# A change to a kernel

A Trainium2 kernel in raw Bass. Each change is traced through the code before it is run; then its result is given, and at the end why.

## The inputs

From the reference program:

~~~python
D_MODEL = 1024
BATCH = 1
SEQ = 256
DEPTH = 1
CHUNK = 64
N_META = 16
META_PAD = (CHUNK - N_META % CHUNK) % CHUNK
RMS_EPS = 1e-6
GLA_HEADS = 4
GLA_DK = D_MODEL // 8
GLA_DV = D_MODEL // 4
GLA_GATE_RANK = 16
GLA_GATE_NORM = 16.0
GLA_QK = GLA_HEADS * GLA_DK
GLA_VW = GLA_HEADS * GLA_DV
SSD_D_INNER = 2 * D_MODEL
SSD_HEADDIM = 64
SSD_HEADS = SSD_D_INNER // SSD_HEADDIM
SSD_GROUPS = 4
SSD_HPG = SSD_HEADS // SSD_GROUPS
SSD_STATE = 128
SSD_CONV = 4
SSD_BC = SSD_GROUPS * SSD_STATE
SSD_XBC = SSD_D_INNER + 2 * SSD_BC
PEER_HEADS = 8
PEER_N_KEYS = 128
PEER_N_EXPERTS = PEER_N_KEYS * PEER_N_KEYS
PEER_KEY_DIM = 256
PEER_HALF = PEER_KEY_DIM // 2
PEER_TOPK = 16
PEER_BLOCK = 256
IN_SPLITS = (GLA_QK, GLA_QK, GLA_VW, GLA_VW, GLA_GATE_RANK, SSD_D_INNER, SSD_XBC, SSD_HEADS, D_MODEL, D_MODEL)
IN_WIDTH = GLA_QK * 2 + GLA_VW * 2 + GLA_GATE_RANK + SSD_D_INNER + SSD_XBC + SSD_HEADS + 2 * D_MODEL
DEPTH_2 = 2
N_A_LAYERS = DEPTH_2 // 2
RET_HEADS = 4
def setup_inputs(seed=0):
    out = dict(first_inputs(seed))
    for name, value in second_inputs(seed + 1).items():
        if name != "x":
            out[name + "_2"] = value
    return out
def setup_inputs(seed=0):
    import zlib
    import numpy as np
    out = dict(_drawn_inputs(seed))
    spreads = {}
    factors = {'ret_norm_post_2': 3.301, 'kv_norm_2': 4.5, 'sb_norm_pre_2': 4.268, 'sb_norm_post_2': 4.96}
    for name, (base, spread) in spreads.items():
        noise = np.random.default_rng([zlib.crc32(name.encode()), seed]).standard_normal(out[name].shape)
        drawn = base * np.exp(spread * noise) if base else spread * noise
        out[name] = __import__('jax').numpy.asarray(drawn.astype(out[name].dtype))
    for name, factor in factors.items():
        out[name] = (out[name] * factor).astype(out[name].dtype)
    return out
~~~

## The kernel

This version passes the check below. Parts that the changes do not touch are left out, as marked.

~~~python
import math
from contextlib import ExitStack
import numpy as np
import concourse.bass as bass
from concourse import mybir
F32 = mybir.dt.float32
F32R = mybir.dt.float32r
U32 = mybir.dt.uint32
ALU = mybir.AluOpType
ACT = mybir.ActivationFunctionType
AX = mybir.AxisListType
D = 1024
NM = 16
TX = 256
T = NM + TX
NTOP = 16
EPS = 1e-6
CH = 1024
NR = 4
NS = 5
AHEAD = 4
XW = 8 * T + 8 * TX
# ... lines 23 to 25 left out
P_LNMIX, P_BGATE, P_GLAN, P_CONVW, P_CONVB, P_DTB, P_ALOG, P_SSDN = 0, 8, 12, 14, 110, 134, 135, 136
# ... lines 27 to 35 left out
    at = [8240, 5136]
# ... lines 37 to 66 left out
PEER_END = next(n for n, c in enumerate(chunk_plan()) if c[1] == "ret_w_in_2")
# ... lines 68 to 79 left out
        self.sem, self.count, self.at = sem, 0, {}
    def up(self, *names):
        self.count += 1
        for name in names:
            self.at[name] = self.count
        return self.sem, 1
    def of(self, *names):
        return self.sem, max(self.at[name] for name in names)
    def now(self):
        return self.sem, self.count
class Counted(Signal):
    def of(self, *names):
        return self.sem, max(self.at.get(name, 1) for name in names)
# ... lines 93 to 100 left out
    def wait_ge(self, sem, value):
        if self.seen.get(sem.name, 0) < value:
            self.seen[sem.name] = value
            self.engine.wait_ge(sem, value)
# ... lines 105 to 109 left out
        for step in self.steps:
# ... lines 111 to 114 left out
def order_of_work():
    done = set()
    at = {"split": 0, "next": 0, "limit": PEER_END, "bank": 0, "steps": 1, "banks": (0, 1, 2, 3)}
# ... lines 118 to 152 left out
    def stream_T(what, consumers, evict, kt=8, ready=None):
# ... lines 154 to 174 left out
    def stream_N(what, blocks, kt, evict, ready=None):
# ... lines 176 to 354 left out
    gates, xs = [("gate", f) for f in range(16)], [("x", f) for f in range(16)]
    yield from stream_T("gx", [(xs if which else gates).pop(0) for which in GATES_XS], gate_or_x)
    yield from silu()
    yield from until(("oT", 1, 1))
    yield from stream_T("ya", range(8), plain("ya"))
# ... lines 360 to 380 left out
    last = Strand(y_side(3))
    yield from last.go()
    sides.append(last)
# ... lines 384 to 387 left out
    def mix_side():
        for f in range(4):
            while ("yb", f) not in done:
# ... lines 391 to 393 left out
    def yb(f, i, b):
        yield say("yb_add", f, i, b)
        done.add(("yb", f))
# ... lines 397 to 401 left out
    yield from stream_T("yb", range(8), yb, kt=16, ready=y_ready)
# ... lines 403 to 450 left out
    def unit_used(u):
        last = PEER_END - 1
        return ("used", last - (last - u) % NS) in done
    def slot_free(j):
# ... lines 455 to 460 left out
        if j < TILES + NS:
            return all(unit_used((2 * (j - TILES) + n) % NS) for n in range(2))
        return ("used", PEER_END - 1) in done
    def gather(m):
# ... lines 465 to 467 left out
        j = min(names, key=lambda j: holds.get(j, -1))
        before = holds.get(j)
        slot_of[m], holds[j] = j, m
        return say("gather", m, j, before)
    def peer_side():
# ... lines 473 to 497 left out
        for m in range(256):
            yield say("dot", m)
            group.append(m)
            if m_next == 256 and m >= LAST_WIDE + 3 and m % 2:
                if not fenced:
                    fenced = True
                    yield say("fence", max(x for x, j in slot_of.items() if TILES <= j < TILES + NS))
# ... lines 505 to 529 left out
            if m == LAST_WIDE + 1:
                tile = Strand(finish_tile(0, max(x for x, j in slot_of.items() if j >= TILES + NS)))
# ... lines 532 to 553 left out
    tile = Strand(finish_tile(1, max(x for x, j in slot_of.items() if j >= TILES + NS)))
# ... lines 555 to 628 left out
    def key(f, i, b):
        yield say("key", f, i, b)
# ... lines 631 to 633 left out
    yield from stream_T("key", range(8), key)
    yield from side_all()
    def sb_side():
# ... lines 637 to 642 left out
        gate = Strand(gating())
# ... lines 644 to 651 left out
        for h in range(8):
            def step():
                if h > 4:
                    yield from gate.go()
# ... lines 656 to 676 left out
        for f in range(12):
            while ("sb_gate", f // 2) not in done:
                yield from gate.go()
# ... lines 680 to 683 left out
        while not gate.over:
            yield from gate.go()
            if not gate.over:
# ... lines 687 to 709 left out
def build(nc, stream, par, rows, con1, con2, xin, meta, subk, peer_uv, out):
    ctx = ExitStack()
    with ctx:
# ... lines 713 to 716 left out
        raw = [sb(f"raw{i}", [128, CH]) for i in range(NR)]
        SLAB = sb("SLAB", [128, 2 * NS * CH + 2 * XW])
        slab_at = nc.sbuf_base - 4 * (2 * NS * CH + 2 * XW)
        def in_slab(name, at, n):
# ... lines 721 to 728 stand in the diff
        AR = sb("AR", [128, ARENA])
        ARR = nc.alloc_sbuf_tensor_at("ARR", [128, ARENA], F32R, offset=nc.sbuf_base - 4 * ARENA)
        ps = [ctx.enter_context(nc.psum_tensor(f"ps{i}", [128, 512], F32)) for i in range(8)]
# ... lines 732 to 735 left out
        def place(name, at, n):
            assert at + n <= ARENA, name
            return AR[:, at:at + n]
# ... lines 739 to 749 left out
        GG = place("GG", 7120, 4 * T).rearrange("p (h t) -> p h t", h=4)
# ... lines 751 to 769 left out
        GA = place("GA", 7120, 2048).rearrange("p (f t) -> p f t", f=8)
        GB = place("GB", 9168, 2048).rearrange("p (f t) -> p f t", f=8)
# ... lines 772 to 775 left out
        CBM = place("CBM", 19408, 512).rearrange("p (b i t) -> p b i t", b=2, i=2)
        M = place("M", 2768, 4096).rearrange("p (b i r t) -> p b i r t", b=2, i=2, r=8)
# ... lines 778 to 783 stand in the diff
        GW = place("GW", 2048, 1024)
        SUBK = place("SUBK", 6144, 2048)
# ... lines 786 to 803 left out
        slots += [SLAB[:, 2 * NS * CH + XW * j + high:2 * NS * CH + XW * j + high + 2048] for j in range(2)]
        slots += [SUBK]
        slots += [SLAB[:, 2048 * j:2048 * j + 2048] for j in range(NS)]
        slots += [SLAB[:, 2 * NS * CH + XW * j:2 * NS * CH + XW * j + 2048] for j in range(2)]
        spare = [(AR, 4096), (AR, 5120), (AR, 20992), (AR, 22016), (AR, 23040), (AR, 24064), (AR, 14848),
                 (SLAB, 2 * NS * CH + high), (SLAB, 2 * NS * CH + high + CH),
                 (SLAB, 2 * NS * CH + XW + high), (SLAB, 2 * NS * CH + XW + high + CH)]
        extra = {i: buf[:, at:at + CH] for i, (buf, at) in zip(EXTRA, spare)}
# ... lines 812 to 827 left out
        KS = place("KS", 4608, 2048).rearrange("p (f t) -> p f t", f=8)
# ... lines 829 to 834 left out
        y_at = [8 * T + TX * f if f < 8 else TX * (f - 8) for f in range(16)]
# ... lines 836 to 838 left out
        RH, SR = SM[:, 20:22], SM[:, 120:122]
# ... lines 840 to 845 left out
        W, X = slice(0, 32), slice(16, T)
        dx, de, dn, ds_, dq, dp = (dts[W, j, :] for j in range(6))
        def wide_home(which, f):
            if which == "ret":
                return XH, XL, ret_at[f]
            return (XH, XL, TX * f) if f < 8 else (*wide_spare, TX * (f - 8))
# ... lines 852 to 869 left out
        def tensor_program(pe, hi, lo, prod, side, act, dve, pool):
# ... lines 871 to 873 left out
            def triple(o, sh, sl, mh, ml, first, last):
                pe.matmul(o, sh, mh, start=first, stop=False)
                pe.matmul(o, sh, ml, start=False, stop=False)
                return pe.matmul(o, sl, mh, start=False, stop=last)
# ... lines 878 to 880 left out
            def features(key, at, stride=TX, xh=XH, xl=XL):
                offset = at if isinstance(at, list) else [at + stride * k for k in range(16)]
                return lambda k, t0, n: (xh[:, offset[k] + t0:offset[k] + t0 + n], xl[:, offset[k] + t0:offset[k] + t0 + n], dve.of((key, k)))
            def from_wide(k, t0, n):
                xh, xl, c = wide_home("sb", k)
                return xh[:, c + t0:c + t0 + n], xl[:, c + t0:c + t0 + n], dve.of(("sb_x", k))
            x = features("turn_x", 0, T)
            moving = {"qkv": x, "g": x, "conv": x, "gx": x, "z": x, "ya": features("o_x", 8 * T), "yb": features("yT", y_at),
                      "out": features("mix", 0, TX, MXH, MXL), "pq": features("h_turn", 0), "rope": features("tile_turn", 0),
# ... lines 890 to 895 stand in the diff
                    return (NM, TX) if 5 <= n < 9 else (0, T)
                if what == "conv":
                    return 0, T
                if what == "gx":
                    return (0, T) if GATES_XS[i - LAST["bc"] - 1] else (NM, TX)
                return 0, TX
            for step, *at in order_of_work():
                if step == "turn_x":
                    k, = at
                    b, f = 4 + k % 4, slice(k * 128, k * 128 + 128)
                    on.wait_ge(*pool.of(("scale", k // 2)))
                    on.wait_ge(*dve.of(("scale", k // 2)))
                    on.wait_ge(*act.of(("scale", k // 2)))
# ... lines 909 to 914 left out
                elif step == "T":
                    what, i, b, k, last, ends = at
                    t0, n = columns_of(what, i)
                    xh, xl, ready = moving[what](k, t0, n)
                    ws = slice(k % 8 * 128, k % 8 * 128 + 128)
                    if k % 8 == 0:
                        on.wait_ge(*lo.of(i))
# ... lines 922 to 928 stand in the diff
                    what, i, b, tt, k, last, ends = at
                    xh, xl, ready = moving[what](k, 128 * tt + (NM if what in ("g", "z") else 0), 128)
                    ws = slice(k % 2 * 512, k % 2 * 512 + 512)
# ... lines 932 to 935 left out
                    m = triple(ps[b][:, :], xh, xl, whi[i % NS][:, ws], wlo[i % NS][:, ws], k == 0, last)
                    if ends:
                        m.then_inc(*prod.up((i, tt)))
# ... lines 939 to 941 left out
                elif step == "gate_sums":
                    on.wait_ge(*act.of("small"))
                    for h in range(4):
                        b = 4 + h
                        bank(b)
                        pe.matmul(ps[b][:, 0:T], PAR[32:48, P_GATE2 + h * 128:P_GATE2 + h * 128 + 128], SMT[32:48, :], start=True,
                                  stop=True).then_inc(*side.up(("gate", h)))
                        free[b] = dve.of(("gate", h))
# ... lines 950 to 963 left out
                elif step == "nat":
                    i, = at
                    c0 = (16, 144, 0)[i]
                    for g in range(3 if i != 1 else 2):
# ... lines 968 to 976 left out
                        m.then_inc(*side.up(("nat", i, g)))
                        free[b] = dve.of(("nat", i, g)) if g == 1 else act.of(("nat", i, g))
                elif step == "gla_state":
# ... lines 980 to 982 left out
                    on.wait_ge(*act.of(("nat", 1, 0)))
                    on.wait_ge(*dve.of(("nat", 1, 1)))
# ... lines 985 to 1027 left out
                elif step == "conv":
                    f, i, b = at
# ... lines 1030 to 1036 stand in the diff
                    on.wait_ge(*act.of(("silu", 19)))
                    bank(b)
# ... lines 1039 to 1082 left out
                elif step == "ssd_y":
# ... lines 1084 to 1087 left out
                        m = pe.matmul(ps[4][:, 64 * r:64 * r + 64], M[:, g % 2, i, r, :], XD[:, i, 64 * r:64 * r + 64], start=True, stop=True)
                    m.then_inc(*side.up(("ssd_y", g, i)))
# ... lines 1090 to 1096 stand in the diff
                elif step == "yT":
                    f, = at
# ... lines 1099 to 1101 left out
                    pe.matmul(ps[b][:, 0:128], Y[:, 0, c], DY[:, g % 2, 0, :], start=True, stop=True)
                    pe.matmul(ps[b][:, 128:256], Y[:, 1, c], DY[:, g % 2, 1, :], start=True, stop=True).then_inc(*side.up(("yT", f)))
# ... lines 1104 to 1110 stand in the diff
                elif step == "h_turn":
                    k, = at
# ... lines 1113 to 1229 left out
                elif step == "sb_feature":
                    k, b = at
# ... lines 1232 to 1238 stand in the diff
                    for i in range(2):
# ... lines 1240 to 1251 left out
                elif step == "sb_scores":
# ... lines 1253 to 1256 left out
                    pe.matmul(ps[b][:, 0:256], KS[:, h, 0:128], QS[:, h, :], start=True, stop=True)
                    bank(b + 1)
                    pe.matmul(ps[b + 1][:, 0:128], KS[:, h, 128:256], QS[:, h, 128:256], start=True,
# ... lines 1260 to 1280 left out
        def scalar_program(a, hi, lo, prod, side, act, dve, pool):
# ... lines 1282 to 1286 left out
            for step, *at in order_of_work():
# ... lines 1288 to 1296 left out
                elif step == "scale":
# ... lines 1298 to 1300 left out
                    a.activation(HX[:, 1, f], HX[:, 1, f], ACT.Copy, scale=ss[:, 1:2]).then_inc(*act.up(("scale", c)))
                elif step == "split":
# ... lines 1303 to 1307 left out
                    if i >= NS:
                        on.wait_ge(*prod.of((i - NS, 1)))
# ... lines 1310 to 1312 left out
                    a.activation(whi[i % NS][:, :], src, ACT.Copy).then_inc(*hi.up(i))
                elif step == "fence":
                    fence = side.of(("sum", at[0]))
                elif step == "turn_x":
# ... lines 1317 to 1319 left out
                    a.activation(XH[:, k * T:k * T + T], ps[4 + k % 4][:, 0:T], ACT.Copy, scale=par_(P_LNMIX + k)).then_inc(*act.up(("turn_x", k)))
                elif step == "qkv":
                    c, i, b = at
                    n = int(c[1:]) if c != "small" else 0
                    on.wait_ge(*prod.of((i, 1)))
                    if c == "small":
                        a.copy(SMT[:, :], ps[b][:, 0:T]).then_inc(*act.up(c))
                    elif c[0] == "k":
                        a.copy(kT[:, n, :], ps[b][:, 0:T]).then_inc(*act.up(c))
                    elif c[0] == "q":
                        a.mul(qT[:, n, :], ps[b][:, 0:TX], 128.0 ** -0.5).then_inc(*act.up(c))
                    else:
                        a.copy(vT[:, n, :], ps[b][:, 0:T]).then_inc(*act.up(c))
                elif step == "gate_soft":
                    on.wait_ge(*dve.of("gate_abs"))
                    a.activation(GE[:, :, :], GE[:, :, :], ACT.Exp, scale=-1.0).then_inc(*act.up())
                    on.wait_ge(*act.now())
                    a.activation(GE[:, :, :], GE[:, :, :], ACT.Ln, bias=1.0).then_inc(*act.up("gate_ln"))
                elif step == "gate_scan":
                    on.wait_ge(*dve.of("gate_scan"))
                    a.activation(GX[:, :, :], GG[:, :, :], ACT.Exp, scale=1.0 / 16).then_inc(*act.up("eG"))
                    a.activation(GE[:, :, :], GG[:, :, :], ACT.Exp, scale=-1.0 / 16).then_inc(*act.up("eGn"))
                elif step == "kd":
                    on.wait_ge(*dve.of("kd_diff"))
                    a.activation(KD[:, :, :], KD[:, :, :], ACT.Exp, scale=1.0 / 16).then_inc(*act.up("kd_exp"))
                elif step == "dt_exp":
                    on.wait_ge(*dve.of("dt_abs"))
                    a.activation(de, de, ACT.Exp, scale=-1.0).then_inc(*act.up("dt_exp"))
# ... lines 1348 to 1353 left out
                elif step == "g":
                    blk, tt, i, b = at
                    on.wait_ge(*prod.of((i, tt)))
                    a.activation(SG[:, tt, blk * 512:blk * 512 + 512], ps[b][:, :], ACT.Silu).then_inc(*act.up(("g", blk, tt)))
                elif step == "nat":
                    i, = at
                    for g in (0, 2) if i != 1 else (0,):
                        on.wait_ge(*side.of(("nat", i, g)))
                        a.copy(vN[:, i, 0:512] if g == 0 else kdN[:, i // 2, :], ps[4 + g][:, :]).then_inc(*act.up(("nat", i, g)))
                elif step == "gla_state":
                    i, hp = at
                    if i == 2:
                        on.wait_ge(*side.of(("gla_state", i, hp)))
                        a.copy(SGLA[:, 2 * hp:2 * hp + 2, :], ps[7][:, :].rearrange("p (h v) -> p h v", h=2)).then_inc(*act.up(("gla_state", i, hp)))
                elif step == "att":
# ... lines 1369 to 1372 left out
                    a.copy(attS[TOP, i, :, :], full[TOP, :, :]).then_inc(*act.up())
                    a.copy(attS[LOW, i, :, 64:128], full[LOW, :, 64:128]).then_inc(*act.up(("att", i)))
# ... lines 1375 to 1387 left out
                elif step == "oT":
                    i, g = at
                    on.wait_ge(*side.of(("oT", i, g)))
                    a.activation(XH[:, 8 * T:].rearrange("p (j g t) -> p j g t", g=2, t=TX)[:, :, g, 128 * i:128 * i + 128],
                                 ps[4 + 3 * g][:, :].rearrange("p (j t) -> p j t", j=4), ACT.Copy,
                                 scale=par_(P_GLAN + g)).then_inc(*act.up(("oT", i, g)))
                elif step == "conv":
                    f, i, b = at
                    dst = XSG[:, (f // 4) % 2, f % 4, :] if f < 16 else BT[:, f - 16, :] if f < 20 else CT[:, f - 20, :]
                    on.wait_ge(*prod.of((i, 1)))
# ... lines 1398 to 1401 left out
                    a.activation(dst, ps[b][:, 0:T], ACT.Identity, bias=par_(P_CONVB + f), scale=par_(P_CONVW + 4 * f + 3)).then_inc(
                        *act.up(("conv", f)))
                elif step == "silu":
                    f, = at
                    dst = XSG[:, (f // 4) % 2, f % 4, :] if f < 16 else BT[:, f - 16, :] if f < 20 else CT[:, f - 20, :]
                    on.wait_ge(*dve.of(("conv", f)))
# ... lines 1408 to 1416 stand in the diff
                    on.wait_ge(*dve.of(("oT", 1, 1)))
                    a.copy(BN[:, i, :], ps[4 + (1, 2, 0)[i]][:, :]).then_inc(*act.up(("bn", i)))
                elif step == "cb":
# ... lines 1420 to 1424 left out
                    a.copy(cbm[0:64, :, :], halves[0:64, :, :]).then_inc(*act.up())
                    a.copy(cbm[64:128, :, 64:128], halves[64:128, :, 64:128]).then_inc(*act.up(("cb", g)))
                elif step == "abs":
# ... lines 1428 to 1430 left out
                    for r in range(4 * half, 4 * half + 4):
                        m = M[:, g % 2, i, r, :]
                        a.activation(m, m, ACT.Abs, bias=STN[:, i, 8 * g + r:8 * g + r + 1], scale=-1.0).then_inc(*act.up())
                elif step == "decay_exp":
                    g, = at
                    on.wait_ge(*act.now())
                    a.activation(M[:, g % 2, :, :, :], M[:, g % 2, :, :, :], ACT.Exp, scale=-1.0).then_inc(*act.up(("decay_exp", g)))
                elif step == "ssd_state":
# ... lines 1439 to 1442 left out
                    a.copy(SS[:, :], ps[6][:, :]).then_inc(*act.up(("ssd_state", g)))
                elif step == "z_silu":
                    blk, tt, i, b = at
                    on.wait_ge(*prod.of((i, tt)))
# ... lines 1447 to 1456 left out
                elif step == "yT":
                    f, = at
                    on.wait_ge(*side.of(("yT", f)))
                    on.wait_ge(*prod.of((LAST["z"] if f >= 8 else LAST["ya"], 1)))
                    a.activation(XH[:, y_at[f]:y_at[f] + TX], ps[4 + f % 4][:, 0:TX], ACT.Copy, scale=par_(P_SSDN + f)).then_inc(*act.up(("yT", f)))
                elif step == "mix":
                    f, = at
                    on.wait_ge(*dve.of(("yb", f)))
                    a.activation(MXH[:, TX * f:TX * f + TX], GA[:, f, :], ACT.Copy, scale=0.5).then_inc(*act.up(("mix", f)))
# ... lines 1466 to 1470 left out
                elif step == "h_turn":
                    k, = at
                    on.wait_ge(*side.of(("h_turn", k)))
                    on.wait_ge(*prod.of((LAST["yb"], 1)))
                    a.activation(XH[:, TX * k:TX * k + TX], ps[k % 4 + 4 * (1 - k // 4)][:, 0:TX], ACT.Copy,
                                 scale=par_(P_FFN + k)).then_inc(*act.up(("h_turn", k)))
# ... lines 1477 to 1482 left out
                elif step == "pq":
                    f, i, b = at
                    on.wait_ge(*prod.of((i, 1)))
                    if f >= 4:
                        on.wait_ge(*side.of(("scores", f // 2 * 2 - 3)))
                    a.copy(QT[:, f // 2 % 2, f % 2, :], ps[b][:, 0:TX]).then_inc(*act.up(("pq", f)))
                elif step == "scores":
# ... lines 1490 to 1493 left out
                    for i in range(2):
                        a.activation(S[i][:, f0:f0 + n, :],
                                     ps[b][:, 256 * i + 128 * j0:256 * i + 128 * (j0 + n)].rearrange("p (f k) -> p f k", f=n),
                                     ACT.Copy, scale=SM[:, 24 + i:25 + i]).then_inc(*act.up(*[("scores", f) for f in range(f0, f0 + n)]))
# ... lines 1498 to 1504 left out
                elif step == "gelu":
                    i, c = picks_of(at)
                    on.wait_ge(*dve.of(("dot", at[-1])))
                    a.activation(CC[:, i, c], AV[:, i, c], ACT.Gelu_apprx_tanh, scale=SM[:, 24 + i:25 + i]).then_inc(*act.up(("gelu", at[0])))
                elif step == "sum":
                    m, group = at
                    if group is not None:
# ... lines 1512 to 1515 left out
                        a.activation(DG[:, m % 4, :], ident, ACT.Copy, scale=CC[:, i, c:c + 1]).then_inc(*act.up(("diagonal", m)))
                elif step == "tile_turn":
# ... lines 1518 to 1520 left out
                    a.activation(XH[:, TX * k:TX * k + TX], ps[4 + k if k < 4 else k - 4][:, 0:TX], ACT.Copy,
                                 scale=SM[:, 32 + k:33 + k]).then_inc(*act.up(("tile_turn", k)))
# ... lines 1523 to 1536 left out
                elif step == "rx":
                    f, i, b = at
                    j = 2 * (f // 2 % 2) + f % 2
                    on.wait_ge(*prod.of((i, 1)))
                    if f >= 4:
                        on.wait_ge(*dve.of(("rope", f // 2 - 2)))
                    a.copy(RX[:, j, :], ps[b][:, 0:TX]).then_inc(*act.up(("rx", f)))
                elif step == "vg":
                    blk, tt, i, b = at
                    on.wait_ge(*prod.of((i, tt)))
                    on.wait_ge(*dve.of("roots_kept"))
                    if blk < 4:
                        a.activation(VN[:, tt, 512 * blk:512 * blk + 512], ps[b][:, :], ACT.Copy,
                                     scale=SR[:, tt:tt + 1]).then_inc(*act.up(("vg", blk, tt)))
                    else:
                        a.activation(SGR[:, tt, 512 * (blk - 4):512 * (blk - 4) + 512], ps[b][:, :], ACT.Silu,
                                     scale=SR[:, tt:tt + 1]).then_inc(*act.up(("vg", blk, tt)))
                elif step == "ret_rows":
# ... lines 1555 to 1557 left out
                    a.copy(ON[:, i, 512 * h:512 * h + 512], ps[6 + i][:, :]).then_inc(*act.up(("ret_rows", h, i)))
                elif step == "ret_root":
                    root("ret", SM[:, 16:24])
                elif step == "ret_gate":
                    h, = at
                    on.wait_ge(*dve.of("ret_bias"))
                    for i in range(2):
                        n, o = 2 * h + i, ON[:, i, 512 * h:512 * h + 512]
                        on.wait_ge(*act.of(("ret_rows", h, i)))
                        a.activation(o, o, ACT.Identity, bias=SM[:, 112 + n:113 + n], scale=SM[:, 16 + n:17 + n]).then_inc(
                            *act.up(("ret_gate", h, i)))
                elif step in ("ret_x", "sb_x"):
# ... lines 1570 to 1572 left out
                    if step == "ret_x" and f >= 8:
                        on.wait_ge(*prod.of((LAST["vg"], 1)))
                    elif step == "sb_x" and f < 8:
                        on.wait_ge(*prod.of((LAST["v2"], 1)))
# ... lines 1577 to 1582 left out
                elif step in ("y1", "y2"):
                    blk, tt, i, b = at
                    c = 24 + 2 * blk + tt
                    on.wait_ge(*prod.of((i, tt)))
# ... lines 1587 to 1590 left out
                elif step == "y_home":
                    k, b = at
                    on.wait_ge(*side.of(("y_home", k)))
                    on.wait_ge(*prod.of((LAST["y1"], 1)))
                    a.activation(XH[:, TX * k:TX * k + TX], ps[b][:, 0:256], ACT.Copy, scale=par_(P_KVN + k)).then_inc(*act.up(("xkv", k)))
                elif step == "sb_feature":
                    k, b = at
                    on.wait_ge(*dve.of(("xkv", k)))
                    a.activation(XH[:, 8 * TX + TX * k:8 * TX + TX * k + TX], ps[b][:, 0:256], ACT.Copy,
                                 scale=par_(P_SBN + k)).then_inc(*act.up(("xsb", k)))
                elif step == "ret_post":
                    for half in range(2):
                        for i in range(2):
                            c = 20 + 2 * half + i
                            on.wait_ge(*dve.of(("ret_post", half, i)))
                            on.wait_ge(*act.now())
# ... lines 1607 to 1616 stand in the diff
                    on.wait_ge(*dve.of("spread_roots"))
                    a.activation(VN[:, tt, 512 * blk:512 * blk + 512], ps[b][:, :], ACT.Copy, scale=RH[:, tt:tt + 1]).then_inc(
                        *act.up(("v2", blk, tt)))
                elif step == "sg":
                    blk, tt, i, b = at
                    on.wait_ge(*prod.of((i, tt)))
                    a.activation(SGR[:, tt, 512 * blk:512 * blk + 512], ps[b][:, :], ACT.Silu, scale=RH[:, tt:tt + 1]).then_inc(
# ... lines 1624 to 1637 left out
                elif step == "sb_out":
                    h, = at
                    on.wait_ge(*side.of(("sb_out", h)))
                    a.copy(ON[:, :, 256 * h:256 * h + 256], ps[4 + 2 * (h % 2)][:, :].rearrange("p (i c) -> p i c", i=2)).then_inc(
# ... lines 1642 to 1644 left out
        def vector_program(v, hi, lo, prod, side, act, dve, pool):
# ... lines 1646 to 1662 left out
            def diagonals(name, dst, scale):
                on.wait_ge(*dve.now())
                v.tensor_scalar(dst[:, 0, :], ident, scale[:, 0:1], None, ALU.mult).then_inc(*dve.up())
                v.tensor_scalar(dst[:, 1, :], ident, scale[:, 1:2], None, ALU.mult).then_inc(*dve.up(name))
# ... lines 1667 to 1677 left out
            def pairs(name, i, h, c):
# ... lines 1679 to 1691 left out
                v.tensor_reduce(SEL[:, :, c], eq, AX.X, ALU.add).then_inc(*dve.up())
# ... lines 1693 to 1695 left out
            for step, *at in order_of_work():
# ... lines 1697 to 1703 left out
                elif step == "scale":
# ... lines 1705 to 1707 left out
                    v.tensor_scalar(HX[:, 0, f], HX[:, 0, f], ss[:, 0:1], None, ALU.mult).then_inc(*dve.up(("scale", c)))
                elif step == "split":
# ... lines 1710 to 1712 left out
                    v.tensor_tensor(wlo[i % NS][:, :], src, whi[i % NS][:, :].bitcast(F32), ALU.subtract).then_inc(*lo.up(i))
                elif step == "turn_x":
# ... lines 1715 to 1717 left out
                    v.scalar_tensor_tensor(XL[:, t], ps[4 + k % 4][:, 0:T], par_(P_LNMIX + k), XH[:, t].bitcast(F32), ALU.mult,
                                           ALU.subtract).then_inc(*dve.up(("turn_x", k)))
                elif step == "gate_sums":
                    for h in range(4):
                        on.wait_ge(*side.of(("gate", h)))
                        v.tensor_scalar(GX[:, h, :], ps[4 + h][:, 0:T], par_(P_BGATE + h), None, ALU.add).then_inc(*dve.up(("gate", h)))
# ... lines 1724 to 1732 left out
                elif step == "kd_diff":
                    on.wait_ge(*dve.now())
                    v.tensor_tensor(KD[:, :, 0:16], GG[:, :, 15:16].broadcast_to([128, 4, 16]), GG[:, :, 0:16], ALU.subtract).then_inc(*dve.up())
                    for h in range(4):
                        gx = GG[:, h, 16:T].rearrange("p (c t) -> p c t", c=4)
                        v.tensor_tensor(KD[:, h, 16:T].rearrange("p (c t) -> p c t", c=4), gx[:, :, 63:64].broadcast_to([128, 4, 64]), gx,
# ... lines 1739 to 1809 left out
                elif step == "nat":
                    i, = at
                    on.wait_ge(*side.of(("nat", i, 1)))
                    v.tensor_copy(vN[:, i, 512:1024], ps[5][:, :]).then_inc(*dve.up(("nat", i, 1)))
# ... lines 1814 to 1822 left out
                elif step == "qS":
                    on.wait_ge(*act.of("q3", "eG"))
                    on.wait_ge(*side.of(("nat", 1, 1)))
                    v.tensor_tensor(chunked(qS[:, :, :], 0), chunked(qT[:, :, :], 0), chunked(GX[:, :, X], 0), ALU.mult).then_inc(*dve.up())
                    v.tensor_tensor(qE1[:, :, :, :], chunked(qT[:, :, :], 1), chunked(GX[:, :, X], 1), ALU.mult).then_inc(*dve.up("qE1"))
                elif step == "kEn":
                    on.wait_ge(*act.of("eGn"))
                    v.tensor_tensor(kEn[:, :, :], kT[:, :, X], GE[:, :, X], ALU.mult).then_inc(*dve.up())
                elif step == "qEn":
                    v.tensor_tensor(qEn[:, :, :], qT[:, :, :], GE[:, :, X], ALU.mult).then_inc(*dve.up())
                elif step == "kE":
                    v.tensor_tensor(kE[:, :, :], kT[:, :, X], GX[:, :, X], ALU.mult).then_inc(*dve.up("kE"))
                elif step == "qS1":
                    on.wait_ge(*dve.of("qE1"))
                    v.tensor_tensor(chunked(qS[:, :, :], 1), qE1[:, :, :, :],
                                    chunked(GX[:, :, X], 0)[:, :, :, 63:64].broadcast_to([128, 4, 2, 64]), ALU.mult).then_inc(*dve.up("qS1"))
# ... lines 1839 to 1857 left out
                elif step == "oT":
# ... lines 1859 to 1861 left out
                    v.scalar_tensor_tensor(place_of(XL), ps[4 + 3 * g][:, :].rearrange("p (j t) -> p j t", j=4), par_(P_GLAN + g),
                                           place_of(XH).bitcast(F32), ALU.mult, ALU.subtract).then_inc(
                                               *dve.up(("oT", i, g), *[("o_x", k) for k in range(8)]))
                elif step == "conv":
# ... lines 1866 to 1868 left out
                    for j in range(3):
                        n = 3 - j
# ... lines 1871 to 1876 stand in the diff
                    g, i = at
                    m = M[:, g % 2, i, :, :]
# ... lines 1879 to 1919 left out
                    v.tensor_tensor(yg, yg, ps[4][:, :], ALU.add).then_inc(*dve.up(("ssd_y", g, i)))
                elif step == "ya":
# ... lines 1922 to 1928 stand in the diff
                    on.wait_ge(*act.of(("z_silu", blk, tt)))
                    on.wait_ge(*dve.of(("ssd_y", blk, tt)))
# ... lines 1931 to 1938 left out
                elif step == "yT":
                    f, = at
                    t = slice(y_at[f], y_at[f] + TX)
                    on.wait_ge(*act.of(("yT", f)))
                    v.scalar_tensor_tensor(XL[:, t], ps[4 + f % 4][:, 0:TX], par_(P_SSDN + f), XH[:, t].bitcast(F32), ALU.mult,
                                           ALU.subtract).then_inc(*dve.up(("yT", f)))
                elif step == "yb_add":
# ... lines 1946 to 1952 stand in the diff
                    f, = at
                    t = slice(TX * f, TX * f + TX)
                    on.wait_ge(*act.of(("mix", f)))
                    v.scalar_tensor_tensor(MXL[:, t], GA[:, f, :], 0.5, MXH[:, t].bitcast(F32), ALU.mult, ALU.subtract).then_inc(
                        *dve.up(("mix", f)))
                elif step == "out_add":
                    blk, tt, i, b = at
                    h = H[:, tt, 512 * blk:512 * blk + 512]
                    on.wait_ge(*prod.of((i, tt)))
                    on.wait_ge(s_h, 16)
                    v.tensor_tensor(h, h, ps[b][:, :], ALU.add).then_inc(*dve.up(("out_add", blk, tt)))
                elif step == "h_turn":
# ... lines 1965 to 1967 left out
                    v.scalar_tensor_tensor(XL[:, t], ps[k % 4 + 4 * (1 - k // 4)][:, 0:TX], par_(P_FFN + k), XH[:, t].bitcast(F32), ALU.mult,
# ... lines 1969 to 2046 left out
                elif step == "tile_turn":
# ... lines 2048 to 2050 left out
                    v.scalar_tensor_tensor(XL[:, t], ps[4 + k if k < 4 else k - 4][:, 0:TX], SM[:, 32 + k:33 + k], XH[:, t].bitcast(F32),
# ... lines 2052 to 2148 left out
                elif step == "y_home":
# ... lines 2150 to 2152 left out
                    v.scalar_tensor_tensor(XL[:, t], ps[b][:, 0:256], par_(P_KVN + k), XH[:, t].bitcast(F32), ALU.mult, ALU.subtract).then_inc(
                        *dve.up(("xkv", k)))
                elif step == "sb_feature":
# ... lines 2156 to 2158 left out
                    v.scalar_tensor_tensor(XL[:, t], ps[b][:, 0:256], par_(P_SBN + k), XH[:, t].bitcast(F32), ALU.mult, ALU.subtract).then_inc(
                        *dve.up(("xsb", k)))
                elif step == "ret_post":
# ... lines 2162 to 2165 left out
                            v.scalar_tensor_tensor(H[:, i, c], YR[:, i, c], SM[:, 24 + i:25 + i], H[:, i, c], ALU.mult, ALU.add).then_inc(
                                *dve.up(("ret_post", half, i)))
# ... lines 2168 to 2173 stand in the diff
                    on.wait_ge(*act.of("h2_squares"))
                    v.memset(J2[:, 0:128], 1.0).then_inc(*dve.up("root_ones"))
                    on.wait_ge(*side.of("spread_roots"))
                    v.tensor_copy(RB, ps[6][:, 0:256]).then_inc(*dve.up("spread_roots"))
                elif step == "query_scale":
                    f, i, b = at
                    on.wait_ge(*prod.of((i, 1)))
                    on.wait_ge(*dve.of("spread_roots"))
                    v.scalar_tensor_tensor(QS[:, f, :], ps[b][:, 0:TX], 128.0 ** -0.5, RB, ALU.mult, ALU.mult).then_inc(*dve.up(("query", f)))
# ... lines 2183 to 2189 stand in the diff
                    h, = at
                    b, u, w = 4 + 2 * (h % 2), UU[:, h % 2, 0:384], WW[:, h % 2, 0:384]
# ... lines 2192 to 2224 left out
        def pool_program(g, hi, lo, prod, side, act, dve, pool):
            on = Passed(g)
            uses = {}
            for step, *at in order_of_work():
                if step == "begin":
                    g.memset(HX[:, 2, :], 0.0).then_inc(*pool.up("meta_zero"))
                elif step == "scale":
                    c, = at
                    if c < 4:
                        f = slice(256 * c, 256 * c + 256)
                        on.wait_ge(*dve.of(("root", "x")))
                        g.tensor_scalar(HX[0:16, 2, f], HX[0:16, 2, f], ss[0:16, 2:3], None, ALU.mult).then_inc(*pool.up(("scale", c)))
                elif step == "gather":
# ... lines 2238 to 2242 left out
                    elif j < EARLY:
                        on.wait_ge(*(dve.of("rows_weighted") if j == 6 else dve.of(("root", "h"))))
                        on.wait_ge(*prod.of((LAST["out"], 1)))
# ... lines 2246 to 2249 left out
                    elif j < TILES + NS:
                        units = [2 * (j - TILES) + n for n in range(2)]
                        on.wait_ge(*prod.of(*[(PEER_END - 1 - (PEER_END - 1 - u) % NS, 1) for u in units]))
                    else:
                        on.wait_ge(*prod.of((PEER_END - 1, 1)))
                    uses[j] = uses.get(j, 0) + 1
                    g.indirect_dma_start(slots[j], None, peer_uv, bass.IndirectOffsetOnAxis(ap=IDX[:, i, c:c + 1], axis=0)).then_inc(s_uv[j], 16)
        def sync_program(sp, hi, lo, prod, side, act, dve, pool):
# ... lines 2258 to 2267 left out
            for step, *at in order_of_work():
# ... lines 2269 to 2281 left out
                elif step == "extra":
                    i, = at
                    on.wait_ge(*prod.of((LAST["yb"], 1)))
# ... lines 2285 to 2303 left out
                elif step == "gain_in":
                    on.wait_ge(*dve.of(("yb", 7)))
# ... lines 2306 to 2352 left out
def lay_stream(inp):
# ... lines 2354 to 2362 left out
    out = np.zeros((len(chunks), 128, CH), np.float32)
    for n, (kind, name, c0, kk, k) in enumerate(chunks):
        width, rows = (128, 1024) if kind == "T" else (512, 256)
        tile = mats[name][kk * rows:kk * rows + rows, c0:c0 + width]
        out[n] = tile.reshape(rows // 128, 128, width).transpose(1, 0, 2).reshape(128, CH)
# ... lines 2368 to 2411 left out
        at = E_RET + 384 * h
# ... lines 2413 to 2445 left out
~~~

## The check

Each version is built for the chip and then run in the instruction-level simulator with its race detector on. The run must end, and the outputs must be finite and agree with the reference within bounds. A version can fail by a data race, a semaphore race, a deadlock, NaN or inf, wrong values, a read of memory that it has not written, or a refusal by the build. The simulator fills memory that was never written with NaN and refuses most reads of bytes that still belong to an earlier tile.

## Change 1, to the kernel above

~~~diff
--- before.py
+++ after.py
@@ -721,8 +721,9 @@
             return nc.alloc_sbuf_tensor_at(name, [128, n], F32R, offset=slab_at + 4 * at)
         whi = [in_slab(f"whi{i}", CH * i, CH) for i in range(NS)]
         wlo = [in_slab(f"wlo{i}", CH * (NS + i), CH) for i in range(NS)]
-        XH = in_slab("XH", 2 * NS * CH, XW)
-        XL = in_slab("XL", 2 * NS * CH + XW, XW)
+        features_hl = in_slab("XHL", 2 * NS * CH, 2 * XW)
+        XH, XL = features_hl[:, 0:XW], features_hl[:, XW:2 * XW]
+        XHL = features_hl[:, :].rearrange("p (a c) -> p a c", a=2)
         C1 = sb("C1", [128, NC1])
         PAR = sb("PAR", [128, NPAR])
         SM = sb("SM", [128, 512])
@@ -778,6 +779,7 @@
         SS = place("SS", 19920, 512)
         IN = place("IN", 20432, 512)
         ZS = place("ZS", 20944, 1024).rearrange("p (b c) -> p b c", b=2)
+        HALF = place("HALF", 512, 256)
         DY = place("DY", 0, 512).rearrange("p (b i c) -> p b i c", b=2, i=2)
         H = place("H", 25600, 2048).rearrange("p (i d) -> p i d", i=2)
         MXH, MXL = ARR[:, 16848:16848 + 2048], ARR[:, 16848 + 2048:16848 + 4096]
@@ -890,6 +892,8 @@
                       "vg": features("tile_turn", 0), "y1": features("ret_x", ret_at), "key": features("xkv", 0),
                       "query": features("xsb", 8 * TX), "v2": features("xkv", 0), "sg": features("xsb", 8 * TX), "y2": from_wide}
             consumer = {}
+            side_by_side = {"gx": [T * k + NM for k in range(8)], "ya": [8 * T + TX * k for k in range(8)], "yb": y_at,
+                            "key": [TX * k for k in range(8)]}
             def columns_of(what, i):
                 n = i - LAST["small"]
                 if what == "qkv":
@@ -922,7 +926,16 @@
                     if k == 0:
                         bank(b)
                     on.wait_ge(*ready)
-                    m = triple(ps[b][:, 0:n], whi[i % NS][:, ws], wlo[i % NS][:, ws], xh, xl, k == 0, last)
+                    if what in side_by_side and n == TX:
+                        c = side_by_side[what][k]
+                        wide = XHL[:, :, c:c + TX]
+                        if k:
+                            pe.matmul(ps[b][:, 0:TX], wlo[i % NS][:, ws], xh, start=False, stop=False)
+                        m = pe.matmul(ps[b][:, :], whi[i % NS][:, ws], wide, start=k == 0, stop=last)
+                        if k == 0:
+                            pe.matmul(ps[b][:, 0:TX], wlo[i % NS][:, ws], xh, start=False, stop=False)
+                    else:
+                        m = triple(ps[b][:, 0:n], whi[i % NS][:, ws], wlo[i % NS][:, ws], xh, xl, k == 0, last)
                     if ends:
                         m.then_inc(*prod.up((i, 1)))
                 elif step == "N":
@@ -1030,7 +1043,7 @@
                     free[b] = dve.of(("conv", f))
                 elif step == "gate":
                     f, i, b = at
-                    free[b] = act.of(("gate", f))
+                    free[b] = dve.of(("gate_sum", f))
                 elif step == "bn":
                     i, = at
                     b, c0 = 4 + (1, 2, 0)[i], (16, 144, 0)[i]
@@ -1090,7 +1103,7 @@
                     free[4] = dve.of(("ssd_y", g, i))
                 elif step == "ya":
                     f, i, b = at
-                    free[b] = dve.of(("ya", f))
+                    free[b] = dve.of(("ya_sum", f))
                 elif step == "z_silu":
                     blk, tt, i, b = at
                     free[b] = act.of(("z_silu", blk, tt))
@@ -1104,7 +1117,7 @@
                     free[b] = dve.of(("yT", f))
                 elif step == "yb_add":
                     f, i, b = at
-                    free[b] = dve.of(("yb_gate", f))
+                    free[b] = dve.of(("yb_sum", f))
                 elif step == "out_add":
                     blk, tt, i, b = at
                     free[b] = dve.of(("out_add", blk, tt))
@@ -1232,7 +1245,7 @@
                     free[b] = dve.of(("xsb", k))
                 elif step == "key":
                     f, i, b = at
-                    free[b] = act.of(("key", f))
+                    free[b] = dve.of(("key", f))
                 elif step == "spread_roots":
                     on.wait_ge(*dve.of("root_ones"))
                     bank(6)
@@ -1408,9 +1421,9 @@
                     a.activation(dst, dst, ACT.Silu).then_inc(*act.up(("silu", f)))
                 elif step == "gate":
                     f, i, b = at
-                    on.wait_ge(*prod.of((i, 1)))
-                    on.wait_ge(*dve.of(("nat", 1, 1)))
-                    a.activation((GA if f < 8 else GB)[:, f % 8, :], ps[b][:, 0:TX], ACT.Tanh, scale=0.5).then_inc(*act.up(("gate", f)))
+                    on.wait_ge(*dve.of(("gate_sum", f)))
+                    gate = (GA if f < 8 else GB)[:, f % 8, :]
+                    a.activation(gate, gate, ACT.Tanh, scale=0.5).then_inc(*act.up(("gate", f)))
                 elif step == "bn":
                     i, = at
                     on.wait_ge(*side.of(("bn", i)))
@@ -1607,10 +1620,6 @@
                             a.activation(J2, H[:, i, 512 * half:512 * half + 512], ACT.Square,
                                          accum_out=SM[:, c:c + 1]).then_inc(*act.up("h2_squares"))
                     root("h2", RH)
-                elif step == "key":
-                    f, i, b = at
-                    on.wait_ge(*prod.of((i, 1)))
-                    a.copy(KS[:, f, :], ps[b][:, 0:TX]).then_inc(*act.up(("key", f)))
                 elif step == "v2_copy":
                     blk, tt, i, b = at
                     on.wait_ge(*prod.of((i, tt)))
@@ -1871,6 +1880,11 @@
                         on.wait_ge(*dve.now())
                         v.scalar_tensor_tensor(dst[:, n:T], ps[b][:, 0:T - n], par_(P_CONVW + 4 * f + j), dst[:, n:T], ALU.mult,
                                                ALU.add).then_inc(*dve.up(("conv", f)))
+                elif step == "gate":
+                    f, i, b = at
+                    on.wait_ge(*prod.of((i, 1)))
+                    on.wait_ge(*act.of("eGn"))
+                    v.tensor_reduce((GA if f < 8 else GB)[:, f % 8, :], ps[b][:, :].rearrange("p (a t) -> p t a", a=2), AX.X, ALU.add).then_inc(*dve.up(("gate_sum", f)))
                 elif step == "cbm_zero":
                     v.memset(CBM[:, :, :, :], 0.0).then_inc(*dve.up("cbm_zero"))
                 elif step == "decay_cb":
@@ -1922,7 +1936,10 @@
                     f, i, b = at
                     on.wait_ge(*prod.of((i, 1)))
                     on.wait_ge(*act.of(("gate", f)))
-                    v.scalar_tensor_tensor(GA[:, f, :], GA[:, f, :], 1.0, ps[b][:, 0:TX], ALU.add, ALU.mult).then_inc(*dve.up(("ya", f)))
+                    on.wait_ge(*dve.now())
+                    v.tensor_reduce(HALF, ps[b][:, :].rearrange("p (a t) -> p t a", a=2), AX.X, ALU.add).then_inc(*dve.up(("ya_sum", f)))
+                    on.wait_ge(*dve.now())
+                    v.scalar_tensor_tensor(GA[:, f, :], GA[:, f, :], 1.0, HALF, ALU.add, ALU.mult).then_inc(*dve.up(("ya", f)))
                 elif step == "z":
                     blk, tt = at
                     yg = Y[:, tt, 512 * blk:512 * blk + 512]
@@ -1946,7 +1963,10 @@
                     f, i, b = at
                     on.wait_ge(*prod.of((i, 1)))
                     on.wait_ge(*act.of(("gate", 8 + f)))
-                    v.scalar_tensor_tensor(GB[:, f, :], GB[:, f, :], 1.0, ps[b][:, 0:TX], ALU.add, ALU.mult).then_inc(*dve.up(("yb_gate", f)))
+                    on.wait_ge(*dve.now())
+                    v.tensor_reduce(HALF, ps[b][:, :].rearrange("p (a t) -> p t a", a=2), AX.X, ALU.add).then_inc(*dve.up(("yb_sum", f)))
+                    on.wait_ge(*dve.now())
+                    v.scalar_tensor_tensor(GB[:, f, :], GB[:, f, :], 1.0, HALF, ALU.add, ALU.mult).then_inc(*dve.up(("yb_gate", f)))
                     on.wait_ge(*dve.now())
                     v.tensor_tensor(GA[:, f, :], GA[:, f, :], GB[:, f, :], ALU.add).then_inc(*dve.up(("yb", f)))
                 elif step == "mix":
@@ -2168,6 +2188,10 @@
                     on.wait_ge(*act.of("h2_squares"))
                     v.tensor_tensor(RH, RH, SM[:, 22:24], ALU.add).then_inc(*dve.up())
                     root("h2", RH, D)
+                elif step == "key":
+                    f, i, b = at
+                    on.wait_ge(*prod.of((i, 1)))
+                    v.tensor_reduce(KS[:, f, :], ps[b][:, :].rearrange("p (a t) -> p t a", a=2), AX.X, ALU.add).then_inc(*dve.up(("key", f)))
                 elif step == "spread_roots":
                     on.wait_ge(*side.of(("y_home", 7)))
                     diagonals("root_diagonals", DN, RH)
@@ -2183,7 +2207,7 @@
                 elif step == "two_keys":
                     h, = at
                     ks = KS[:, h:h + 2, :]
-                    on.wait_ge(*act.of(("key", h + 1)))
+                    on.wait_ge(*dve.of(("key", h + 1)))
                     on.wait_ge(*dve.of("spread_roots"))
                     v.tensor_tensor(ks, ks, RB.unsqueeze(1).broadcast_to([128, 2, 256]), ALU.mult).then_inc(*dve.up(("two_keys", h)))
                 elif step == "sb_scores":
~~~

### Trace

1. The hunks in order.
 - XH and XL become column slices of one slab tensor; XHL views both as [128, 2, XW].
 - HALF: 256 new columns of AR, at 512..768.
 - `side_by_side`: column offsets for gx, ya, yb and key.
 - The T step: two matmuls in place of three, writing all 512 columns of ps[b].
 - `free[b]` for gate, ya, yb_add and key: new names, all on dve.
 - ACT gate: Tanh in place on GA/GB, waiting on `gate_sum`.
 - ACT key: removed.
 - DVE gate: new tensor_reduce of ps[b] into GA/GB.
 - DVE ya and yb_add: reduce into HALF, then the old operation from HALF.
 - DVE key: new reduce into KS; `two_keys` now waits on dve.

2. Slab layout. XW = 8*272 + 8*256 = 4224. XH formerly began at 2*NS*CH and XL at 2*NS*CH + XW; the single tensor begins at the same place with 2*XW columns, so the slices keep every address. XHL with a=2 has step 4224 between halves, inside a partition, and stays within the tensor's row. The dtype remains F32R. Printed uses slice first and then bitcast or rearrange, which works on a slice too. Total space is unchanged.

3. Do the offsets match the old operands? gx: `features("turn_x", 0, T)` with t0 = NM gives 272k + 16; the list holds `T * k + NM`, so k=0 is 16, k=4 is 1104, k=7 is 1920. ya: 8T + 256k in both. yb: `y_at` in both, 16 entries; k=0 is 2176, k=7 is 3968, k=8 is 0 and k=15 is 1792. key: 256k in both. For the x half of gx, n = T = 272, so the old triple runs. qkv is absent from the dictionary. The indices agree.

4. Accumulation, run by hand. At k=0 the wide product starts the bank: columns 0..255 get whi*xh and 256..511 get whi*xl. Then wlo*xh adds into 0..255 with start=False. Could the second one overwrite? The Trainium skill's PSUM page says a matmul write sets the bits of its columns, and one without first_mm adds where the bit is set, so it adds. At k=3, wlo*xh adds and then the wide one adds. At k=7 the wide one comes last with stop=last. The bank is 2 KiB, one 512-column output, which is legal. Adding the two halves yields the same three terms.

5. Could the increment miss a matmul? `m` is the wide matmul. For k=0 the low product follows m, but a chunk holds eight 128-column pieces, so an end falls at k=7 or k=15, where wide is issued last. The TensorE page says matmuls complete in program order. The increment covers all earlier ones. At yb's k=8, `k % 8 == 0` waits `lo.of(i)`, and `if k:` keeps start off.

6. Are XL bytes ready for the wide read? `ready` is dve.of((key, k)), raised by the XL write, which itself follows XH. That one wait covers both halves.

7. Bank reuse. The full-width write follows `bank(b)`. After gate the bank is released by `gate_sum`, the reduce that now reads PSUM; ACT no longer reads the bank. ya_sum, yb_sum and dve key are likewise the last bank readers. Every new name is raised once for each f in a printed line. Existing dve ("gate", h) differs from ("gate_sum", f), so no value is displaced.

8. DVE gate writes GA, 7120..9168, and GB, 9168..11216; GG occupies 7120..8208. Is GG still being read? ACT reads it for eG and eGn; the new wait on eGn covers both by count. DVE's own kd_diff read is covered by a wait that DVE passes after it, for `kd_exp`, which ACT raises only after waiting for `kd_diff`. The former ACT line waited for dve ("nat", 1, 1). Does dropping it expose a reader? DVE performs that nat copy itself, after `side.of(("nat", i, 1))`; where it comes earlier in the common order, the PE reads before it are ordered too. The positions in GATES_XS and the GLA strand are left out, so this point stays open but no printed line puts gate ahead of nat.

9. Could the eGn wait form a cycle? The old ACT gate waited for a result that hangs on nat(1), which follows the KD exponentials where banks 4 and 5 are shared with the earlier nats; ACT's gate_scan therefore had to precede gate in its own program. All programs walk one order, so eGn lies behind DVE's gate step. No cycle appears.

10. ACT gate now waits `gate_sum` f and rewrites the same slice in place. DVE ya waits act ("gate", f) before reading GA; yb_add waits ("gate", 8 + f). Write, rewrite and read are chained.

11. HALF: who writes before the read? In ya, the reduce raises ya_sum, `dve.now()` is awaited, then the scalar_tensor_tensor reads it. The next f begins with `dve.now()`, so the previous read has finished. yb_add has the same pair, and its later add waits `dve.now()` again. This respects the VectorE page's warning that a same-engine read after write needs a semaphore.

12. HALF against neighbours: DY ends at 512, GW starts at 2048, M at 2768; HALF ends at 768. Other tenants of 512..2048 stand in omitted lines. PE's attention work is behind the ya chunk's prod. Printed placements show no overlap.

13. Legality of the reduces. One PSUM input, viewed p t a with step 256 on the innermost axis, reduced over X to [128, 256]; output fp32 in SBUF. VectorE may read PSUM, and all 512 columns were written at k=0. fp32 accumulation raises no precision question.

14. Key: KS at 4608..6656 is written by DVE after prod. Are former ACT users of those bytes ordered? The key matmuls wait dve ("xkv", k), whose XL calculation uses the ACT xkv result, so earlier ACT work is behind it. `two_keys` h waits dve ("key", h + 1), which by count includes key h. The removed ACT block carried only its own prod wait; v2_copy names its own waits for prod and spread_roots.

15. Weighing. No fault follows from the printed lines. The riskiest access is the DVE write into GA over GG and its neighbours; `on.wait_ge(*act.of("eGn"))` with the waits that DVE passes after kd_diff closes it for GG. The remaining doubt is the omitted tenants of HALF and of the GA/GB columns. The forecast is a pass.

Verdict before the run: it passes the check (chance of passing: 75 in 100).

### Result

The version passed the check. It also gave the right result on a Trainium2 chip.

## Why change 1 passed

A near version read memory that it had not written, or went out of bounds:

~~~text
RuntimeError: Attempt to read data for sbuf tensor XHL_61 (id: 23) accessed memory that's potentially conflicting with
  - XH_59 (line 721, 
~~~

From that version to this one:

~~~diff
--- before.py
+++ after.py
@@ -722,7 +722,7 @@
         whi = [in_slab(f"whi{i}", CH * i, CH) for i in range(NS)]
         wlo = [in_slab(f"wlo{i}", CH * (NS + i), CH) for i in range(NS)]
-        XH = in_slab("XH", 2 * NS * CH, XW)
-        XL = in_slab("XL", 2 * NS * CH + XW, XW)
-        XHL = in_slab("XHL", 2 * NS * CH, 2 * XW).rearrange("p (a c) -> p a c", a=2)
+        features_hl = in_slab("XHL", 2 * NS * CH, 2 * XW)
+        XH, XL = features_hl[:, 0:XW], features_hl[:, XW:2 * XW]
+        XHL = features_hl[:, :].rearrange("p (a c) -> p a c", a=2)
         C1 = sb("C1", [128, NC1])
         PAR = sb("PAR", [128, NPAR])
~~~

The place most likely to break is the wide moving operand `wide = XHL[:, :, c:c + TX]`, which takes the high and low parts in one read. The values arrive through `XH` and `XL`.

In the near version, `XHL` was a separate `in_slab` allocation of 2*XW columns, laid over the separate allocations `XH` and `XL`. No engine line printed writes under the name `XHL`. The message says that a read of sbuf tensor `XHL_61` met memory potentially conflicting with `XH_59`. The list is cut off there. `XL` is likely next, since XHL's second half covers it.

The passing version makes one allocation, `features_hl`, and takes `XH, XL = features_hl[:, 0:XW], features_hl[:, XW:2 * XW]` and `XHL` from it as views. Writer and reader then name the same tensor. The addresses are equal in both versions: XW is 8*272 + 8*256 = 4224, and the second half starts 4224 columns after the first.

The deciding rule comes from the check and the message: in most reads, as in this one, bytes still belonging to an earlier tile may not be read through another one, however well the addresses agree. The near version on the chip was not run.

The trace in hindsight. The forecast was right. One reason given is false: step 5 says that `if k:` keeps start off at k=8, but `start=k == 0` does that, and `if k:` only puts the low product first. The conclusion of step 5 stands. Step 2 touched the deciding place: it saw one tensor with XH and XL as slices and recounted 4224. It argued only that "the slices keep every address", which also holds for the refused near version; it did not ask under which tensor's name the bytes are written. Step 6 closed the timing of both halves but not the ownership. The pass settles, for the simulator, the doubts of steps 8 and 12 about unseen tenants of GA, GB and HALF. Those steps rested on left-out lines. Step 5 assumed where `ends` falls, and step 9 argued the place of gate_scan from an order not printed.

To carry over. When a change reads two adjacent on-chip buffers through one wider view, check that the view and the writers' names are slices of a single allocation; for most reads equal addresses do not help when the bytes were written through one allocation and are read through another laid over it. Overlap alone is not refused, since `SLAB` lies over `whi` and `wlo` in the version that passes.
